# A change to a kernel

A Trainium2 kernel in raw Bass. Each change is traced through the code before it is run; then its result is given, and at the end why.

## The inputs

From the reference program:

~~~python
D_MODEL = 1024
BATCH = 1
SEQ = 256
DEPTH = 2
N_A_LAYERS = DEPTH // 2
N_B_LAYERS = DEPTH - N_A_LAYERS
PLE_DIM = 256
DN_ALPHA = (2.0 * DEPTH) ** 0.25
DN_BETA = (8.0 * DEPTH) ** -0.25
NORM_EPS = 1e-5
ML_HEADS = 8
ML_QK_DIM = D_MODEL // (2 * ML_HEADS)
ML_V_DIM = D_MODEL // ML_HEADS
ML_CHUNK = 64
ML_Q_END = ML_HEADS * ML_QK_DIM
ML_K_END = 2 * ML_HEADS * ML_QK_DIM
ML_V_END = ML_K_END + ML_HEADS * ML_V_DIM
ML_I_END = ML_V_END + ML_HEADS
ML_F_END = ML_I_END + ML_HEADS
ML_IN_COLS = ML_F_END + D_MODEL
MLA_HEADS = 8
MLA_NOPE_DIM = 128
MLA_ROPE_DIM = 64
MLA_V_DIM = 128
MLA_KV_RANK = 256
MLA_Q_RANK = 384
ROPE_THETA = 10000.0
ATTN_BLOCK = 128
PEER_HEADS = 8
PEER_N_KEYS = 128
PEER_N_EXPERTS = PEER_N_KEYS * PEER_N_KEYS
PEER_KEY_DIM = 256
PEER_HALF = PEER_KEY_DIM // 2
PEER_TOPK = 16
PEER_BLOCK = 128
DEPTH_2 = 1
HEAD_DIM = 64
NSA_HEADS = 8
NSA_KV_HEADS = 2
NSA_GROUP = NSA_HEADS // NSA_KV_HEADS
CMP_BLOCK = 32
CMP_STRIDE = 16
CMP_HIDDEN = 256
def setup_inputs(seed=0):
    out = dict(first_inputs(seed))
    for name, value in second_inputs(seed + 1).items():
        if name != "x":
            out[name + "_2"] = value
    return out
def setup_inputs(seed=0):
    import zlib
    import numpy as np
    out = dict(_drawn_inputs(seed))
    spreads = {}
    factors = {'a_hn_g': 3.746,
     'kv_norm_g': 7.147,
     'b_q_norm_g': 8.0,
     'cmp_pos_k_2': 48.537,
     'cmp_b1_k_2': 200.0,
     'cmp_pos_v_2': 3.539,
     'cmp_b1_v_2': 28.634,
     'conv_b_2': 5.374,
     'conv_ln_g_2': 2.997,
     'conv_ln_b_2': 8.0,
     'gla_b_alpha_2': 8.0,
     'gla_norm_g_2': 4.3,
     'ple_norm_g_2': 25.849,
     'cmp_w1_k_2': 2.677}
    for name, (base, spread) in spreads.items():
        noise = np.random.default_rng([zlib.crc32(name.encode()), seed]).standard_normal(out[name].shape)
        drawn = base * np.exp(spread * noise) if base else spread * noise
        out[name] = jnp.asarray(drawn.astype(out[name].dtype))
    for name, factor in factors.items():
        out[name] = (out[name] * factor).astype(out[name].dtype)
    return out
~~~

## The kernel

This version passes the check below. Parts that the changes do not touch are left out, as marked.

~~~python
import math
from contextlib import ExitStack
import concourse.bass as bass
import numpy as np
from concourse import mybir
F32 = mybir.dt.float32
I32 = mybir.dt.int32
U32 = mybir.dt.uint32
ALU = mybir.AluOpType
ACT = mybir.ActivationFunctionType
AX = mybir.AxisListType
P = 128
T = 256
TT = T // P
D = 1024
# ... lines 16 to 20 left out
EPS1, EPS2 = 1e-5, 1e-6
# ... lines 22 to 29 left out
CC, CW = 256, 31
GH, GK, GV, GR, GCH = 4, 128, 256, 16, 64
# ... lines 32 to 44 left out
def constants():
# ... lines 46 to 62 left out
    at, where = 0, {}
# ... lines 64 to 67 left out
def build(nc, a, consts, cwhere, scratch, out):
    ctx = ExitStack()
    with ctx:
# ... lines 71 to 78 left out
        Y = sb("Y", [P, TT, D])
# ... lines 80 to 85 left out
        def con(name, rows_=P):
            at, n = cwhere[name]
            return CN[0:rows_, at:at + n]
        ident = con("ident")
# ... lines 90 to 95 left out
        def tick(name, n=1):
            S(name)
            count[name] += n
            return sems[name], n
        def now(name):
            return S(name), count[name]
        def nth(name, n):
            return S(name), base.get(name, 0) + n
        chain = {nc.vector: "dve_step", nc.scalar: "act_step", nc.gpsimd: "pool_step"}
        jobs, numbered = {}, [0]
        def job(name):
            jobs[name] = numbered[0]
            numbered[0] += 1
            return result(name)
        def result(name):
            return bank[jobs[name] % 8]
        def turn(name):
            return jobs[name] // 8 + 1
        def bank_ready(name):
            return S(f"bank_ready{jobs[name] % 8}")
        def bank_free(name):
            return S(f"bank_free{jobs[name] % 8}")
# ... lines 118 to 148 left out
        for tt in range(TT):
# ... lines 150 to 152 left out
        for tt in range(TT):
# ... lines 154 to 181 left out
        mm, tr = nc.tensor.matmul, nc.tensor.transpose
        def mul(out_, lhsT, rhs, start, stop):
            return mm(out_, lhsT, rhs, start=start, stop=stop, skip_group_check=True)
        BOTH = tuple(range(TT))
# ... lines 186 to 205 left out
        def copy(e, o, i, scale=None):
            if e is nc.scalar:
                return nc.scalar.activation(o, i, ACT.Copy, scale=scale or 1.0)
            if scale:
                return nc.vector.tensor_scalar(o, i, scale, None, ALU.mult)
            return nc.vector.tensor_copy(o, i)
# ... lines 212 to 233 left out
        V = nc.vector
        A = nc.scalar
        G = nc.gpsimd
        def pool_power(name_in, n_in, name_out, cells):
            G.wait_ge(*nth(name_in, n_in))
            at, _ = cwhere["minus_half"]
# ... lines 240 to 265 left out
        def dve_layer_norm(src, dst, g, b, eps, key, done, tiles=BOTH, root=False):
            n = src.shape[2]
            for tt in tiles:
                pieces = max(1, n // 512)
                for c in range(pieces):
                    w = n // pieces
                    V.bn_stats(stat[:, 16 + 6 * c:22 + 6 * c], src[:, tt, c * w:(c + 1) * w]).then_inc(*tick("dve_step"))
                    V.wait_ge(*now("dve_step"))
                V.bn_aggr(stat[:, 4 * tt:4 * tt + 2], stat[:, 16:16 + 6 * pieces]).then_inc(*tick("dve_step"))
                V.wait_ge(*now("dve_step"))
                V.tensor_scalar(stat[:, 8 + tt:9 + tt], stat[:, 4 * tt + 1:4 * tt + 2], eps, None, ALU.add).then_inc(*tick(key + "_var"))
                V.wait_ge(*now(key + "_var"))
            if root:
                V.wait_ge(*nth(key + "_root", 1))
                dve_rstd(stat[:, 8 + tiles[0]:9 + tiles[-1]], stat[:, 48 + tiles[0]:49 + tiles[-1]])
            else:
                V.wait_ge(*nth(key + "_rstd", 1))
            for tt in tiles:
                V.scalar_tensor_tensor(src[:, tt, :], src[:, tt, :], stat[:, 4 * tt:4 * tt + 1], g, ALU.subtract, ALU.mult).then_inc(*tick("dve_step"))
                V.wait_ge(*now("dve_step"))
                V.scalar_tensor_tensor(dst[:, tt, :], src[:, tt, :], stat[:, 8 + tt:9 + tt], b, ALU.mult, ALU.add).then_inc(*tick(done))
                V.wait_ge(*now(done))
# ... lines 288 to 330 left out
        PE = nc.tensor
# ... lines 332 to 342 left out
        small_at, at = {}, 0
# ... lines 344 to 359 left out
        def small(k):
            at, n = small_at[k]
            return SMALL[:, at:at + n]
# ... lines 363 to 388 left out
        def mlstm(block, st):
# ... lines 390 to 532 left out
            def _(dve):
# ... lines 534 to 564 left out
                for i in range(MH + 2):
# ... lines 566 to 573 left out
                    if i >= 2:
                        h = i - 2
                        V.wait_ge(*nth("h_rstd", h + 1))
                        V.scalar_tensor_tensor(NMR[:, h, :], MV2[:, h, :, 0], -1.0, VR[:, h, :], ALU.mult, ALU.mult).then_inc(*tick("head_stats"))
                    if 1 <= i <= MH:
# ... lines 579 to 588 left out
                        V.tensor_scalar(Y[:, 0, h * MV:(h + 1) * MV], n2[:, 0, 0:MV], DN[:, h, 0:1], None, ALU.mult).then_inc(*tick("dve_step"))
                        V.tensor_scalar(Y[:, 1, h * MV:(h + 1) * MV], n2[:, 1, 0:MV], DN[:, h, 1:2], None, ALU.mult).then_inc(bank_free(f"n{h}"), 1)
                        V.wait_ge(bank_free(f"n{h}"), turn(f"n{h}"))
                        for tt in range(TT):
                            V.bn_stats(BST[:, tt, :], Y[:, tt, h * MV:(h + 1) * MV]).then_inc(*tick("dve_step"))
# ... lines 594 to 598 left out
                V.wait_ge(*nth("head_normed", MH * TT))
                for tt in range(TT):
                    V.tensor_tensor(Y[:, tt, :], Y[:, tt, :], OG[:, tt, :], ALU.mult).then_inc(*tick("y_ready"))
# ... lines 602 to 676 left out
        def weigh(block, st, n):
            l, tt, _ = passes[n]
            @block.scalar
            def _(act):
                A.wait_ge(*nth("dots_done", 1))
                A.activation(ACTV[:, tt, :], ACTV[:, tt, :], ACT.Gelu).then_inc(*tick("gelu_done"))
                A.activation(Y[:, tt, :], X[:, tt, :], ACT.Copy, scale=ALPHA).then_inc(*tick("gelu_done"))
                A.wait_ge(*now("gelu_done"))
            @block.vector
            def _(dve):
# ... lines 687 to 689 left out
                V.wait_ge(*nth("gelu_done", 2))
# ... lines 691 to 704 left out
        def peer_route(block, st, l, tiles, tag):
# ... lines 706 to 759 left out
            def _(act):
                for g in range(4):
                    A.wait_ge(bank_ready(f"kt{g}"), turn(f"kt{g}"))
                    b = result(f"kt{g}")
                    copy(A, KEYT[:, 4 * g:4 * g + 4, :], b[:, :].rearrange("p (k n) -> p k n", k=4)).then_inc(bank_free(f"kt{g}"), 1)
                take_turn(A, "xt", XT, [(tt, g) for tt in tiles for g in range(2)])
                for e in range(4):
                    for i in range(len(tiles)):
# ... lines 768 to 770 left out
                        for x, tt in enumerate(tiles[:-1]):
                            copy(A, QP[tt][:, c, :], b[:, :, x * P:(x + 1) * P]).then_inc(*tick("act_step"))
                        copy(A, QP[tiles[-1]][:, c, :], b[:, :, (len(tiles) - 1) * P:]).then_inc(bank_free(f"q{e}{i}"), 1)
                for x, tt in enumerate(tiles):
                    A.wait_ge(*nth("top_shifted", x + 1))
# ... lines 776 to 778 left out
            def _(dve):
                def best8(source, vals, idxs, at, ks):
                    for k in ks:
                        V.max(vals[:, k, at:at + 8], source(k)).then_inc(*tick("dve_step"))
                    V.wait_ge(*now("dve_step"))
                    for k in ks:
                        V.max_index(idxs[:, k, at:at + 8], vals[:, k, at:at + 8], source(k)).then_inc(*tick("dve_step"))
# ... lines 786 to 789 left out
                for tt in tiles:
# ... lines 791 to 858 left out
                    V.wait_ge(*nth("gate_exp", tiles.index(tt) + 1))
# ... lines 860 to 867 left out
        def embed(block, st, src, gate_key, proj_key, which, before=None, tiles=BOTH):
# ... lines 869 to 901 left out
            def _(act):
                for tt in tiles:
                    A.wait_ge(bank_ready(f"pt{tt}"), turn(f"pt{tt}"))
                    b = result(f"pt{tt}")
                    copy(A, PTT[:, :, tt * P:(tt + 1) * P], b[:, 0:T].rearrange("p (k t) -> p k t", k=2)).then_inc(bank_free(f"pt{tt}"), 1)
                if before:
                    before[0]()
                for cb in range(2):
                    for tt in tiles:
                        A.wait_ge(bank_ready(f"p{cb}{tt}"), turn(f"p{cb}{tt}"))
                        copy(A, PW[:, tt, cb * 512:cb * 512 + 512], result(f"p{cb}{tt}")[:, :]).then_inc(bank_free(f"p{cb}{tt}"), 1)
# ... lines 913 to 935 left out
        def mla(block, st, tt, KNT, VM, KRT):
# ... lines 937 to 961 left out
            def _(pe):
# ... lines 963 to 970 left out
                pe.wait_ge(*nth("latents_ready", 1))
# ... lines 972 to 976 left out
                tr(b[0:ROPE, KVR:KVR + P], KRR[:, 0, :], ident).then_inc(bank_ready("ckt"), 1)
# ... lines 978 to 1011 left out
                for e in range(2):
                    pe.wait_ge(*nth("q_rotated", e + 1))
# ... lines 1014 to 1021 left out
                for i in range(AH + 2):
                    if i < AH:
# ... lines 1024 to 1029 left out
                        mul(b[:, n - P:n], ident, con("mask_q"), False, True).then_inc(bank_ready(f"s{h}"), 1)
# ... lines 1031 to 1059 left out
            def _(act):
                take_turn(A, "xt", XT, [(tt, 0), (tt, 1)])
                A.wait_ge(*nth("angles", 1))
                A.activation(TRIG[:, :, :], ANG[:, :, :], ACT.Sin).then_inc(*tick("trig"))
                A.wait_ge(*now("trig"))
                for i, (name, c, dst) in enumerate((("ck", KVR + ROPE, CK), ("cq", QR, CQ))):
                    A.wait_ge(bank_ready(name), turn(name))
                    copy(A, dst[:, :], result(name)[:, 0:c]).then_inc(bank_free(name), 1)
# ... lines 1068 to 1074 left out
                copy(A, CKT[:, :, :], b[:, 0:KVR].rearrange("p (k t) -> p k t", k=2)).then_inc(*tick("act_step"))
                copy(A, KRT[:, t], b[0:ROPE, KVR:KVR + P]).then_inc(bank_free("ckt"), 1)
                A.wait_ge(bank_ready("cqt"), turn("cqt"))
                copy(A, CQT[:, :, :], result("cqt")[:, 0:QR].rearrange("p (k t) -> p k t", k=3)).then_inc(bank_free("cqt"), 1)
                quad = lambda b: b[:, :].rearrange("p (k t) -> p k t", k=4)
                for i in range(2):
                    A.wait_ge(bank_ready(f"kn{i}"), turn(f"kn{i}"))
                    copy(A, KNT[:, 4 * i:4 * i + 4, t], quad(result(f"kn{i}"))).then_inc(bank_free(f"kn{i}"), 1)
                for hb in range(2):
                    A.wait_ge(bank_ready(f"vv{hb}"), turn(f"vv{hb}"))
                    copy(A, VM[:, tt, hb * 512:hb * 512 + 512], result(f"vv{hb}")[:, :]).then_inc(bank_free(f"vv{hb}"), 1)
                for e in range(2):
                    A.wait_ge(bank_ready(f"qn{e}"), turn(f"qn{e}"))
                    copy(A, QNT[:, 4 * e:4 * e + 4, :], quad(result(f"qn{e}"))).then_inc(bank_free(f"qn{e}"), 1)
                for e in range(2):
                    A.wait_ge(bank_ready(f"qrt{e}"), turn(f"qrt{e}"))
                    copy(A, QRT[:, 4 * e:4 * e + 4, :], quad(result(f"qrt{e}"))[0:ROPE]).then_inc(bank_free(f"qrt{e}"), 1)
                for h in range(AH):
                    A.wait_ge(bank_ready(f"s{h}"), turn(f"s{h}"))
                    b = result(f"s{h}")
                    A.wait_ge(*nth("max_ready", h + 1))
# ... lines 1096 to 1098 left out
                    if h >= 1:
# ... lines 1100 to 1103 left out
                        copy(A, PRT[g % 2][:, :], result(f"t{g}")[:, 0:n]).then_inc(bank_free(f"t{g}"), 1)
# ... lines 1105 to 1107 left out
                copy(A, PRT[g % 2][:, :], result(f"t{g}")[:, 0:n]).then_inc(bank_free(f"t{g}"), 1)
# ... lines 1109 to 1111 left out
            def _(dve):
# ... lines 1113 to 1115 left out
                V.tensor_scalar(ANG[:, 0, :], con("freq"), POSF[:, 0:1], None, ALU.mult).then_inc(*tick("dve_step"))
# ... lines 1117 to 1150 left out
                V.wait_ge(*nth("trig", 1))
# ... lines 1152 to 1156 left out
                V.wait_ge(*nth("latent_sq", 2))
# ... lines 1158 to 1162 left out
                V.wait_ge(*nth("latent_root", 1))
                dve_rstd(MS[:, 0:2], MS[:, 2:4])
                V.scalar_tensor_tensor(CK[:, 0:KVR], CK[:, 0:KVR], MS[:, 0:1], small("kv_norm_g"), ALU.mult, ALU.mult).then_inc(*tick("dve_step"))
                V.wait_ge(*now("dve_step"))
                V.scalar_tensor_tensor(CQ[:, :], CQ[:, :], MS[:, 1:2], small("b_q_norm_g"), ALU.mult, ALU.mult).then_inc(*tick("latents_ready"))
# ... lines 1168 to 1176 left out
                for i in range(AH + 2):
# ... lines 1178 to 1186 left out
                    if i >= 2:
# ... lines 1188 to 1192 left out
                        V.tensor_scalar(Y[:, tt, h * AV:(h + 1) * AV], result(f"o{h}")[:, 0:AV], RS[:, h:h + 1], None, ALU.mult).then_inc(bank_free(f"o{h}"), 1)
# ... lines 1194 to 1197 left out
                dve_layer_norm(Y, X, rows[0][:, 0, :], rows[0][:, 1, :], EPS1, "b_ln", "x_ready", tiles=(tt,), root=True)
        def dve_rms(key, g):
            dve_mean_square(key, D, EPS2)
            for tt in range(TT):
                V.scalar_tensor_tensor(Y[:, tt, :], X[:, tt, :], stat[:, 12 + tt:13 + tt], g, ALU.mult, ALU.mult).then_inc(*tick("h_ready"))
# ... lines 1203 to 1211 left out
                KCMP = sb("KCMP", [P, NKV * NCMP], F32, st)
# ... lines 1213 to 1217 left out
        def mixers_in(block, st, QT, KS, VS, NG, KCMP, VCMP, BIAS):
# ... lines 1219 to 1224 left out
            SGC = sb("SGC", [P, 2, T], F32, st)
            CH = sb("CH", [P, 2, CW - 1 + T], F32, st)
            CACC = sb("CACC", [P, 2, T], F32, st)
            CV = sb("CV", [P, TT, CC], F32, st)
            CV2 = SGC
            GAT = sb("GAT", [GR, T], F32, st)
            LX = sb("LX", [P, TT, GK], F32, st)
            LA = sb("LA", [P, TT, GK], F32, st)
# ... lines 1233 to 1236 left out
            QG = sb("QG", [P, T], F32, st)
            KG = sb("KG", [P, T], F32, st)
            KDC = sb("KDC", [P, T], F32, st)
            KDT = sb("KDT", [P, TT, GK], F32, st)
            QBD = sb("QBD", [P, TT, GH, P], F32, st)
            AM = sb("AM", [P, TT, GH, P], F32, st)
            STB = sb("STB", [P, 3, GV], F32, st)
            GVS = sb("GVS", [P, TT, GV], F32, st)
            GRS = sb("GRS", [P, TT, GV], F32, st)
            GO = sb("GO", [P, TT, GV], F32, st)
            GSQ = CACC
            GST = sb("GST", [P, TT * GH], F32, st)
            DK, DV = GK // GH, GV // GH
            NCH = T // GCH
            @block.tensor
            def _(pe):
                b = job("bvec")
                if turn("bvec") > 1:
                    PE.wait_ge(bank_free("bvec"), turn("bvec") - 1)
                mul(b[0:NH, 0:384], RELB[:, :], con("onehot", BUCKETS), True, True).then_inc(bank_ready("bvec"), 1)
                b = job("post")
                if turn("post") > 1:
                    PE.wait_ge(bank_free("post"), turn("post") - 1)
                for k in range(2):
                    last = tr(b[:, k * 16:(k + 1) * 16], CPOS[:, k, :], ident[0:CB // 2, 0:CB // 2])
                last.then_inc(bank_ready("post"), 1)
                b = job("cwt")
                if turn("cwt") > 1:
                    PE.wait_ge(bank_free("cwt"), turn("cwt") - 1)
                for k in range(2):
                    last = tr(b[:, k * 32:k * 32 + CW], CONVW[:, k * P:(k + 1) * P], ident[0:CW, 0:CW])
                last.then_inc(bank_ready("cwt"), 1)
                pe_turn(PE, "xt", Y, "h_ready")
# ... lines 1270 to 1297 left out
                w = slot_of("n_in4")
                pe_colpair(PE, w, "gqk", XT, [0, 128])
                for tt in range(TT):
                    pe_rows(PE, w, f"gv{tt}", XT, tt, 256, 256)
                weight_read("n_in4", "gv1")
                pe.wait_ge(*landed("n_in5"))
                w = slot_of("n_in5")
                pe_colpair(PE, w, "ga", XT, [0], GR)
                for tt in range(TT):
                    pe_rows(PE, w, f"gr{tt}", XT, tt, GR, 256)
                weight_read("n_in5", "gr1")
                pe.wait_ge(bank_free("ga"), turn("ga"))
                for tt in range(TT):
                    b = job(f"la{tt}")
# ... lines 1312 to 1318 stand in the diff
                    b = job(f"hid{k}")
                    if turn(f"hid{k}") > 1:
                        PE.wait_ge(bank_free(f"hid{k}"), turn(f"hid{k}") - 1)
                    for t2 in range(2):
                        for j in range(CB // 2):
# ... lines 1324 to 1337 stand in the diff
                if turn("kcmp") > 1:
                    PE.wait_ge(bank_free("kcmp"), turn("kcmp") - 1)
                for t2 in range(2):
                    last = mul(b[0:HD, 0:NKV * NCMP], W2[:, 0, t2, :], HID[:, 0, t2, :], t2 == 0, t2 == 1)
                last.then_inc(bank_ready("kcmp"), 1)
                b = job("vcmp")
                if turn("vcmp") > 1:
                    PE.wait_ge(bank_free("vcmp"), turn("vcmp") - 1)
                for g in range(NKV):
# ... lines 1347 to 1395 stand in the diff
                A.wait_ge(bank_ready("post"), turn("post"))
                b = result("post")
                copy(A, POST[:, :, :], b[:, 0:32].rearrange("p (k j) -> p k j", k=2)).then_inc(bank_free("post"), 1)
                A.wait_ge(bank_ready("cwt"), turn("cwt"))
                b = result("cwt")
                copy(A, CWT[:, :, 0:CW], b[:, 0:64].rearrange("p (k j) -> p k j", k=2)[:, :, 0:CW]).then_inc(bank_free("cwt"), 1)
                take_turn(A, "xt", XT, [(0, 0), (1, 0)])
                for i in range(2):
                    A.wait_ge(bank_ready(f"nq{i}"), turn(f"nq{i}"))
                    b = result(f"nq{i}")
                    copy(A, QT[:, 2 * i:2 * i + 2, :], pair(b), HD ** -0.5).then_inc(bank_free(f"nq{i}"), 1)
                def spread(dst, src, name):
                    for head in range(NKV):
                        for half in range(2):
                            ins = copy(A, dst(slice(HD * half, HD * half + HD), head), src(slice(HD * head, HD * head + HD)))
                            if (head, half) == (1, 1):
                                ins.then_inc(bank_free(name), 1)
                            else:
                                ins.then_inc(*tick("act_step"))
# ... lines 1415 to 1417 left out
                for s in range(2):
# ... lines 1419 to 1421 left out
                    for tt in range(TT):
                        A.wait_ge(bank_ready(f"vs{s}{tt}"), turn(f"vs{s}{tt}"))
                        b = result(f"vs{s}{tt}")
                        if s == 1:
                            A.activation(NG[:, tt, :, :].rearrange("p h n -> p (h n)"), b[:, 128:152], ACT.Sigmoid).then_inc(*tick("act_step"))
                            A.wait_ge(*now("act_step"))
                        copy(A, VS[:, s, tt, :], b[:, 0:128]).then_inc(bank_free(f"vs{s}{tt}"), 1)
# ... lines 1429 to 1433 left out
                copy(A, QG[:, :], b[:, 0:T], DK ** -0.5).then_inc(*tick("act_step"))
                copy(A, KG[:, :], b[:, T:2 * T]).then_inc(bank_free("gqk"), 1)
                for tt in range(TT):
                    A.wait_ge(bank_ready(f"gv{tt}"), turn(f"gv{tt}"))
                    b = result(f"gv{tt}")
                    copy(A, GVS[:, tt, :], b[:, 0:GV]).then_inc(bank_free(f"gv{tt}"), 1)
                A.wait_ge(bank_ready("ga"), turn("ga"))
                b = result("ga")
                copy(A, GAT[:, :], b[0:GR, 0:T]).then_inc(bank_free("ga"), 1)
                for tt in range(TT):
                    A.wait_ge(bank_ready(f"gr{tt}"), turn(f"gr{tt}"))
                    b = result(f"gr{tt}")
                    A.activation(GRS[:, tt, :], b[:, 0:GV], ACT.Silu).then_inc(bank_free(f"gr{tt}"), 1)
                logsig_steps(LA[:, :, :], "decay")
                A.wait_ge(bank_ready("gb"), turn("gb"))
                b = result("gb")
                copy(A, BS[:, :], b[:, 0:T]).then_inc(*tick("decay_sums"))
                A.wait_ge(*now("decay_sums"))
                A.activation(E1[:, :], b[:, 0:T], ACT.Exp).then_inc(*tick("act_step"))
                A.activation(E2[:, :], b[:, 0:T], ACT.Exp, scale=-1.0).then_inc(*tick("act_step"))
                for c in range(NCH):
                    s = slice(c * GCH, (c + 1) * GCH)
                    ins = A.activation(E3[:, s], b[:, s], ACT.Exp, scale=-1.0, bias=BS[:, (c + 1) * GCH - 1:(c + 1) * GCH])
                    if c < NCH - 1:
# ... lines 1458 to 1463 stand in the diff
                    for t2 in range(2):
                        ins = A.activation(HID[:, k, t2, :], b[:, t2 * 32:t2 * 32 + NKV * NCMP], ACT.Silu, bias=B1[:, k, t2:t2 + 1])
                        if t2 == 0:
# ... lines 1467 to 1472 stand in the diff
                copy(A, KCMP[HD:P, :], b[0:HD, 0:NKV * NCMP]).then_inc(bank_free("kcmp"), 1)
# ... lines 1474 to 1486 stand in the diff
                for c in range(2):
                    V.memset(CH[:, c, 0:CW - 1], 0.0).then_inc(*tick("dve_step"))
                dve_rms("mix", rows[0][:, 2, :])
                V.wait_ge(bank_ready("bvec"), turn("bvec"))
                b = result("bvec")
                V.tensor_tensor(BVEC[:, :], b[0:NH, 0:384], con("future", NH), ALU.add).then_inc(bank_free("bvec"), 1)
                take_turn(V, "xt", XT, [(0, 1), (1, 1)])
                V.wait_ge(bank_free("ck"), turn("ck"))
                V.wait_ge(bank_free("post"), turn("post"))
                for k in range(2):
                    for g in range(NKV):
                        for half in range(2):
                            r = slice(HD * half, HD * half + HD)
                            row = CT[r, k, g, half:half + 1]
# ... lines 1501 to 1510 left out
                for j in range(CW):
                    for c in range(2):
                        x = CH[:, c, j:j + T]
                        if j == 0:
                            ins = V.tensor_scalar(CACC[:, c, :], x, CWT[:, c, 0:1], CONVB[:, c:c + 1], ALU.mult, ALU.add)
                        else:
                            dve.wait_ge(S("dve_step"), count["dve_step"] - 1)
                            ins = V.scalar_tensor_tensor(CACC[:, c, :], x, CWT[:, c, j:j + 1], CACC[:, c, :], ALU.mult, ALU.add)
                        if (j, c) == (CW - 1, 1):
                            ins.then_inc(*tick("conv_ready"))
                            V.wait_ge(*now("conv_ready"))
                        else:
                            ins.then_inc(*tick("dve_step"))
                for tt in range(TT):
                    V.wait_ge(bank_ready(f"la{tt}"), turn(f"la{tt}"))
                    b = result(f"la{tt}")
                    V.tensor_tensor(LX[:, tt, :], b[:, 0:GK], small("gla_b_alpha_2"), ALU.add).then_inc(bank_free(f"la{tt}"), 1)
                V.wait_ge(bank_free("la0"), turn("la0"))
                V.wait_ge(bank_free("la1"), turn("la1"))
                V.scalar_tensor_tensor(LA[:, :, :], LX[:, :, :], -1.0, LX[:, :, :], ALU.mult, ALU.max).then_inc(*tick("decay_abs"))
                V.wait_ge(*now("decay_abs"))
                V.wait_ge(*nth("decay_ln", 1))
                V.scalar_tensor_tensor(LA[:, :, :], LX[:, :, :], 0.0, LA[:, :, :], ALU.min, ALU.subtract).then_inc(*tick("dve_step"))
                V.wait_ge(*now("dve_step"))
                V.tensor_scalar(LA[:, :, :], LA[:, :, :], 1.0 / 16.0, None, ALU.mult).then_inc(*tick("decay_ready"))
                V.wait_ge(*now("decay_ready"))
                V.wait_ge(bank_free("gb"), turn("gb"))
                V.wait_ge(bank_free("gqk"), turn("gqk"))
                V.tensor_tensor(KDC[:, :], KG[:, :], E3[:, :], ALU.mult).then_inc(*tick("k_decayed"))
                V.wait_ge(*now("k_decayed"))
                V.tensor_tensor(KG[:, :], KG[:, :], E2[:, :], ALU.mult).then_inc(*tick("dve_step"))
                V.tensor_tensor(QG[:, :], QG[:, :], E1[:, :], ALU.mult).then_inc(*tick("dve_step"))
                V.wait_ge(*now("dve_step"))
                V.wait_ge(*nth("cleared", 3))
                for h in range(GH):
                    r = slice(DK * h, DK * h + DK)
                    ins = V.tensor_copy(QBD[r, :, h, :], QG[r, :].rearrange("p (t q) -> p t q", t=TT))
                    if h < GH - 1:
                        ins.then_inc(*tick("dve_step"))
# ... lines 1550 to 1555 stand in the diff
                    b = result(f"at{tt}")
                    V.copy_predicated(AM[:, tt, :, :], mask, b[:, :].rearrange("p (h t) -> p h t", h=GH)).then_inc(bank_free(f"at{tt}"), 1)
                for c in range(NCH - 1):
                    V.wait_ge(bank_ready(f"sd{c}"), turn(f"sd{c}"))
                    b = result(f"sd{c}")
                    end = (c + 1) * GCH - 1
                    for h in range(GH):
                        r, s = slice(DK * h, DK * h + DK), slice(h * DV, (h + 1) * DV)
                        if c == 0:
                            ins = V.tensor_copy(STB[r, 0, s], b[r, s])
                        else:
                            ins = V.scalar_tensor_tensor(STB[r, c, s], STB[r, c - 1, s], E1[r, end:end + 1], b[r, s], ALU.mult, ALU.add)
                        if h == GH - 1:
                            ins.then_inc(bank_free(f"sd{c}"), 1)
                            V.wait_ge(bank_free(f"sd{c}"), turn(f"sd{c}"))
                        else:
# ... lines 1572 to 1582 stand in the diff
                    copy(V, GO[:, tt, :], b[:, 0:GV]).then_inc(bank_free(f"go{tt}"), 1)
                V.wait_ge(bank_free("go0"), turn("go0"))
                V.wait_ge(bank_free("go1"), turn("go1"))
                V.tensor_tensor(GSQ[:, :, :], GO[:, :, :], GO[:, :, :], ALU.mult).then_inc(*tick("dve_step"))
                V.wait_ge(*now("dve_step"))
                heads = lambda x: x[:, :, :].rearrange("p t (h v) -> p (t h) v", v=DV)
                V.tensor_reduce(GST[:, :], heads(GSQ), AX.X, ALU.add).then_inc(*tick("dve_step"))
                V.wait_ge(*now("dve_step"))
                V.tensor_scalar(GST[:, :], GST[:, :], 1.0 / DV, EPS2, ALU.mult, ALU.add).then_inc(*tick("gla_var"))
                V.wait_ge(*now("gla_var"))
                V.wait_ge(*nth("gla_rstd", 1))
                V.tensor_tensor(heads(GO), heads(GO), GST[:, :].unsqueeze(2).broadcast_to([P, TT * GH, DV]), ALU.mult).then_inc(*tick("dve_step"))
                V.wait_ge(*now("dve_step"))
                V.tensor_tensor(GO[:, :, :], GO[:, :, :], small("gla_norm_g_2").unsqueeze(1).broadcast_to([P, TT, GV]), ALU.mult).then_inc(*tick("dve_step"))
# ... lines 1597 to 1599 left out
                V.tensor_tensor(Y[:, :, 768:1024], GO[:, :, :], GRS[:, :, :], ALU.mult).then_inc(*tick("dve_step"))
                V.wait_ge(*now("dve_step"))
                V.wait_ge(*nth("bias_here", 1))
# ... lines 1603 to 1605 left out
                at, _ = cwhere["seen"]
                for tt in range(TT):
                    V.tensor_scalar(NG[:, tt, :, 0], NG[:, tt, :, 0], CN[:, at + tt:at + tt + 1], None, ALU.mult).then_inc(*tick("dve_step"))
                    V.wait_ge(*now("dve_step"))
            @block.gpsimd
            def _(pool):
# ... lines 1612 to 1614 left out
                for t in (QBD, AM, STB):
# ... lines 1616 to 1628 left out
                pool_layer_norm("conv")
                pool_power("gla_var", 1, "gla_rstd", GST[:, :])
        def nsa_attention(block, st, QT, KS, VS, NG, KCMP, VCMP, BIAS):
# ... lines 1632 to 1644 left out
            def _(pe):
                for i in range(NH + 2):
                    if i < NH:
                        h, g = i, i // (NH // NKV)
                        r = slice(HD * (h % 2), HD * (h % 2) + HD)
                        q = QT[r, h // 2, :]
                        b = job(f"s{h}")
# ... lines 1652 to 1657 left out
                        b = job(f"w{h}")
# ... lines 1659 to 1662 left out
                    if 1 <= i <= NH:
                        h = i - 1
                        pe.wait_ge(*nth("probs_ready", h + 1))
                        p = PR[h % 2]
                        b = job(f"ts{h}")
                        if turn(f"ts{h}") > 1:
                            PE.wait_ge(bank_free(f"ts{h}"), turn(f"ts{h}") - 1)
                        for j in range(3):
                            tr(b[:, j * P:(j + 1) * P], p[:, j * P:(j + 1) * P], ident)
                        tr(b[0:NCMP, 384:512], p[:, 384:384 + NCMP], ident).then_inc(bank_ready(f"ts{h}"), 1)
                        b = job(f"tw{h}")
                        if turn(f"tw{h}") > 1:
                            PE.wait_ge(bank_free(f"tw{h}"), turn(f"tw{h}") - 1)
                        for j in range(3):
                            tr(b[:, j * P:(j + 1) * P], p[:, WIN + j * P:WIN + (j + 1) * P], ident)
                        tr(b[0:N0, 384:512], p[:, 384 + NCMP:WIN], ident).then_inc(bank_ready(f"tw{h}"), 1)
                    if i >= 2:
                        h = i - 2
                        g = h // (NH // NKV)
                        v = slice(g * HD, (g + 1) * HD)
                        pe.wait_ge(bank_free(f"ts{h}"), turn(f"ts{h}"))
                        pe.wait_ge(bank_free(f"tw{h}"), turn(f"tw{h}"))
                        b = job(f"o{h}")
# ... lines 1686 to 1695 left out
            def _(act):
                for i in range(NH + 1):
                    if i < NH:
                        h = i
                        A.wait_ge(*nth("max_ready", h + 1))
                        for n, (c, w) in enumerate(groups):
                            ins = A.activation(PR[h % 2][:, c:c + w], PR[h % 2][:, c:c + w], ACT.Exp, bias=MX[:, h, n:n + 1], accum_out=SM[:, h, n:n + 1])
                            if n < 5:
                                ins.then_inc(*tick("act_step"))
# ... lines 1705 to 1707 left out
                    if i >= 1:
# ... lines 1709 to 1713 left out
                        copy(A, PTS[h % 2][:, 0, :], b[:, 0:384]).then_inc(*tick("act_step"))
                        copy(A, PTC[h % 2][:, 0, :], b[0:NCMP, 384:512]).then_inc(bank_free(f"ts{h}"), 1)
            @block.vector
            def _(dve):
                for n in range(6):
                    V.tensor_copy(G6[:, :, n], NG[:, 1 - n % 2, :, branch[n]]).then_inc(*tick("dve_step"))
                for i in range(NH + 2):
# ... lines 1721 to 1740 left out
                    if 1 <= i <= NH:
# ... lines 1742 to 1746 left out
                        copy(V, PTS[h % 2][:, 1, :], b[:, 0:384]).then_inc(*tick("dve_step"))
                        copy(V, PTC[h % 2][0:N0, 1, :], b[0:N0, 384:512]).then_inc(bank_free(f"tw{h}"), 1)
                        V.wait_ge(*nth("probs_ready", h + 1))
# ... lines 1750 to 1753 left out
                    if i >= 2:
# ... lines 1755 to 1761 left out
                        for tt in range(TT):
                            V.tensor_reduce(Y[:, tt, h * HD:(h + 1) * HD], m[:, 1 - tt::2, :].rearrange("p n d -> p d n"), AX.X, ALU.add).then_inc(*tick("dve_step"))
                        V.wait_ge(*now("dve_step"))
        def mixers_out(block, st):
            @block.tensor
            def _(pe):
                pe_turn(PE, "yt", Y, None)
# ... lines 1769 to 1780 left out
            def _(dve):
                take_turn(V, "yt", XT, [(0, 1), (1, 1)])
                for cb in range(2):
                    for tt in range(TT):
                        s = slice(cb * 512, cb * 512 + 512)
# ... lines 1786 to 1792 left out
        def ffn(block, st):
# ... lines 1794 to 1796 left out
            def _(pe):
                pe_turn(PE, "xt", Y, "h_ready")
# ... lines 1799 to 1802 left out
                for e in range(len(ffe) - 1):
# ... lines 1804 to 1806 left out
                    for i in range((ffe[e + 1] - ffe[e]) // P):
                        f = 4 * e + i
                        b = job(f"gu{f}")
# ... lines 1810 to 1833 left out
            def _(act):
                act_squares(X, Y, "ffn_sq", D)
                take_turn(A, "xt", XT, [(0, 0), (1, 0)])
                for f in range(FF // P):
# ... lines 1838 to 1841 left out
                    A.activation(SG[f % 2][:, :], b[:, 0:T], ACT.Silu).then_inc(*tick("silu_done"))
                    A.wait_ge(*now("silu_done"))
            @block.vector
            def _(dve):
# ... lines 1846 to 1848 left out
                for f in range(FF // P):
                    V.wait_ge(*nth("silu_done", f + 1))
# ... lines 1851 to 1875 left out
        def final_norm(block, st):
# ... lines 1877 to 1879 left out
            def _(dve):
                dve_mean_square("fin", D, EPS2)
                for tt in range(TT):
                    V.scalar_tensor_tensor(Y[:, tt, :], X[:, tt, :], stat[:, 12 + tt:13 + tt], rows[1][:, 1, :], ALU.mult, ALU.mult).then_inc(*tick("out_ready"))
# ... lines 1884 to 1913 left out
        phase(last, with_pool=True)
# ... lines 1915 to 1941 left out
~~~

## The check

Each version is built for the chip and then run in the instruction-level simulator with its race detector on. The run must end, and the outputs must be finite and agree with the reference within bounds. A version can fail by a data race, a semaphore race, a deadlock, NaN or inf, wrong values, a read of memory that it has not written, or a refusal by the build. The simulator fills memory that was never written with NaN and refuses most reads of bytes that still belong to an earlier tile.

## Change 1, to the kernel above

~~~diff
--- before.py
+++ after.py
@@ -1312,7 +1312,7 @@
                     if turn(f"la{tt}") > 1:
                         PE.wait_ge(bank_free(f"la{tt}"), turn(f"la{tt}") - 1)
                     mul(b[:, 0:GK], GAT[:, tt * P:(tt + 1) * P], WAL[:, :], True, True).then_inc(bank_ready(f"la{tt}"), 1)
-                for k in range(2):
+                def hidden(k):
                     pe.wait_ge(*landed(f"w1{'kv'[k]}"))
                     w = slot_of(f"w1{'kv'[k]}")
                     pe.wait_ge(*nth("blocks_ready", 4 * (k + 1)))
@@ -1324,14 +1324,58 @@
                             last = mul(b[:, t2 * 32:t2 * 32 + NKV * NCMP], w[:, j, t2 * P:(t2 + 1) * P], FLT[:, k, j, :], j == 0, j == 15)
                     last.then_inc(bank_ready(f"hid{k}"), 1)
                     weight_read(f"w1{'kv'[k]}", f"hid{k}")
-                    if k == 0:
-                        pe.wait_ge(*nth("decay_ready", 1))
-                        b = job("gb")
-                        if turn("gb") > 1:
-                            PE.wait_ge(bank_free("gb"), turn("gb") - 1)
-                        for tt in range(TT):
-                            last = mul(b[:, tt * P:(tt + 1) * P], LA[:, tt, :], con("tri"), True, True)
-                        last.then_inc(bank_ready("gb"), 1)
+                hidden(0)
+                pe.wait_ge(*nth("decay_ready", 1))
+                b = job("gb")
+                if turn("gb") > 1:
+                    PE.wait_ge(bank_free("gb"), turn("gb") - 1)
+                for tt in range(TT):
+                    last = mul(b[:, tt * P:(tt + 1) * P], LA[:, tt, :], con("tri"), True, True)
+                last.then_inc(bank_ready("gb"), 1)
+                pe.wait_ge(*nth("conv_ready", 1))
+                b = job("cvt")
+                if turn("cvt") > 1:
+                    PE.wait_ge(bank_free("cvt"), turn("cvt") - 1)
+                for tt in range(TT):
+                    for c in range(2):
+                        last = tr(b[:, (2 * tt + c) * P:(2 * tt + c + 1) * P], CACC[:, c, tt * P:(tt + 1) * P], ident)
+                last.then_inc(bank_ready("cvt"), 1)
+                pe.wait_ge(*nth("k_decayed", 1))
+                b = job("kdt")
+                if turn("kdt") > 1:
+                    PE.wait_ge(bank_free("kdt"), turn("kdt") - 1)
+                for tt in range(TT):
+                    last = tr(b[:, tt * P:(tt + 1) * P], KDC[:, tt * P:(tt + 1) * P], ident)
+                last.then_inc(bank_ready("kdt"), 1)
+                pe.wait_ge(*nth("q_spread", 1))
+                for tt in range(TT):
+                    b = job(f"at{tt}")
+                    if turn(f"at{tt}") > 1:
+                        PE.wait_ge(bank_free(f"at{tt}"), turn(f"at{tt}") - 1)
+                    mul(b[:, :], KG[:, tt * P:(tt + 1) * P], QBD[:, tt, :, :], True, True).then_inc(bank_ready(f"at{tt}"), 1)
+                pe.wait_ge(bank_free("kdt"), turn("kdt"))
+                pe.wait_ge(bank_free("gv0"), turn("gv0"))
+                pe.wait_ge(bank_free("gv1"), turn("gv1"))
+                for c in range(NCH - 1):
+                    r = slice(GCH * (c % 2), GCH * (c % 2) + GCH)
+                    b = job(f"sd{c}")
+                    if turn(f"sd{c}") > 1:
+                        PE.wait_ge(bank_free(f"sd{c}"), turn(f"sd{c}") - 1)
+                    mul(b[:, 0:GV], KDT[r, c // 2, :], GVS[r, c // 2, :], True, True).then_inc(bank_ready(f"sd{c}"), 1)
+                hidden(1)
+                for tt in range(TT):
+                    pe.wait_ge(bank_free(f"at{tt}"), turn(f"at{tt}"))
+                    pe.wait_ge(*nth("state_ready", 2 * tt + 1))
+                    b = job(f"go{tt}")
+                    if turn(f"go{tt}") > 1:
+                        PE.wait_ge(bank_free(f"go{tt}"), turn(f"go{tt}") - 1)
+                    for h in range(GH):
+                        mul(b[:, h * DV:(h + 1) * DV], AM[:, tt, h, :], GVS[:, tt, h * DV:(h + 1) * DV], h == 0, False)
+                    for c in range(2 * tt, 2 * tt + 2):
+                        if c:
+                            r = GCH * (c % 2)
+                            last = mul(b[r:r + GCH, 0:GV], QG[:, c * GCH:(c + 1) * GCH], STB[:, c - 1, :], False, True)
+                    last.then_inc(bank_ready(f"go{tt}"), 1)
                 pe.wait_ge(bank_free("hid0"), turn("hid0"))
                 pe.wait_ge(bank_free("hid1"), turn("hid1"))
                 b = job("kcmp")
@@ -1347,49 +1391,6 @@
                     for t2 in range(2):
                         last = mul(b[0:NCMP, g * HD:(g + 1) * HD], HID[:, 1, t2, g * NCMP:(g + 1) * NCMP], W2[:, 1, t2, :], t2 == 0, t2 == 1)
                 last.then_inc(bank_ready("vcmp"), 1)
-                pe.wait_ge(*nth("k_decayed", 1))
-                b = job("kdt")
-                if turn("kdt") > 1:
-                    PE.wait_ge(bank_free("kdt"), turn("kdt") - 1)
-                for tt in range(TT):
-                    last = tr(b[:, tt * P:(tt + 1) * P], KDC[:, tt * P:(tt + 1) * P], ident)
-                last.then_inc(bank_ready("kdt"), 1)
-                pe.wait_ge(*nth("q_spread", 1))
-                for tt in range(TT):
-                    b = job(f"at{tt}")
-                    if turn(f"at{tt}") > 1:
-                        PE.wait_ge(bank_free(f"at{tt}"), turn(f"at{tt}") - 1)
-                    mul(b[:, :], KG[:, tt * P:(tt + 1) * P], QBD[:, tt, :, :], True, True).then_inc(bank_ready(f"at{tt}"), 1)
-                pe.wait_ge(bank_free("kdt"), turn("kdt"))
-                pe.wait_ge(bank_free("gv0"), turn("gv0"))
-                pe.wait_ge(bank_free("gv1"), turn("gv1"))
-                for c in range(NCH - 1):
-                    r = slice(GCH * (c % 2), GCH * (c % 2) + GCH)
-                    b = job(f"sd{c}")
-                    if turn(f"sd{c}") > 1:
-                        PE.wait_ge(bank_free(f"sd{c}"), turn(f"sd{c}") - 1)
-                    mul(b[:, 0:GV], KDT[r, c // 2, :], GVS[r, c // 2, :], True, True).then_inc(bank_ready(f"sd{c}"), 1)
-                for tt in range(TT):
-                    pe.wait_ge(bank_free(f"at{tt}"), turn(f"at{tt}"))
-                    pe.wait_ge(*nth("state_ready", 2 * tt + 1))
-                    b = job(f"go{tt}")
-                    if turn(f"go{tt}") > 1:
-                        PE.wait_ge(bank_free(f"go{tt}"), turn(f"go{tt}") - 1)
-                    for h in range(GH):
-                        mul(b[:, h * DV:(h + 1) * DV], AM[:, tt, h, :], GVS[:, tt, h * DV:(h + 1) * DV], h == 0, False)
-                    for c in range(2 * tt, 2 * tt + 2):
-                        if c:
-                            r = GCH * (c % 2)
-                            last = mul(b[r:r + GCH, 0:GV], QG[:, c * GCH:(c + 1) * GCH], STB[:, c - 1, :], False, True)
-                    last.then_inc(bank_ready(f"go{tt}"), 1)
-                pe.wait_ge(*nth("conv_ready", 1))
-                b = job("cvt")
-                if turn("cvt") > 1:
-                    PE.wait_ge(bank_free("cvt"), turn("cvt") - 1)
-                for tt in range(TT):
-                    for c in range(2):
-                        last = tr(b[:, (2 * tt + c) * P:(2 * tt + c + 1) * P], CACC[:, c, tt * P:(tt + 1) * P], ident)
-                last.then_inc(bank_ready("cvt"), 1)
             @block.scalar
             def _(act):
                 act_squares(X, Y, "mix_sq", D)
@@ -1458,6 +1459,9 @@
                         ins.then_inc(*tick("act_step"))
                     else:
                         ins.then_inc(bank_free("gb"), 1)
+                A.wait_ge(bank_ready("kdt"), turn("kdt"))
+                b = result("kdt")
+                copy(A, KDT[:, :, :], b[:, 0:T].rearrange("p (t d) -> p t d", t=TT)).then_inc(bank_free("kdt"), 1)
                 for k in range(2):
                     A.wait_ge(bank_ready(f"hid{k}"), turn(f"hid{k}"))
                     b = result(f"hid{k}")
@@ -1467,6 +1471,10 @@
                             ins.then_inc(*tick("act_step"))
                         else:
                             ins.then_inc(bank_free(f"hid{k}"), 1)
+                A.wait_ge(*nth("conv_normed", TT))
+                for tt in range(TT):
+                    A.activation(Y[:, tt, 512:512 + CC], CV2[:, tt, :], ACT.Silu).then_inc(*tick("act_step"))
+                    A.wait_ge(*now("act_step"))
                 A.wait_ge(bank_ready("kcmp"), turn("kcmp"))
                 b = result("kcmp")
                 copy(A, KCMP[0:HD, :], b[0:HD, 0:NKV * NCMP]).then_inc(*tick("act_step"))
@@ -1474,13 +1482,6 @@
                 A.wait_ge(bank_ready("vcmp"), turn("vcmp"))
                 b = result("vcmp")
                 copy(A, VCMP[:, :, :], b[0:NCMP, 0:NKV * HD].rearrange("p (g d) -> p g d", g=NKV)).then_inc(bank_free("vcmp"), 1)
-                A.wait_ge(bank_ready("kdt"), turn("kdt"))
-                b = result("kdt")
-                copy(A, KDT[:, :, :], b[:, 0:T].rearrange("p (t d) -> p t d", t=TT)).then_inc(bank_free("kdt"), 1)
-                A.wait_ge(*nth("conv_normed", TT))
-                for tt in range(TT):
-                    A.activation(Y[:, tt, 512:512 + CC], CV2[:, tt, :], ACT.Silu).then_inc(*tick("act_step"))
-                    A.wait_ge(*now("act_step"))
             @block.vector
             def _(dve):
                 params_here(dve)
@@ -1550,6 +1551,11 @@
                     else:
                         ins.then_inc(*tick("q_spread"))
                         V.wait_ge(*now("q_spread"))
+                V.wait_ge(bank_ready("cvt"), turn("cvt"))
+                b = result("cvt")
+                copy(V, CV[:, :, :], b[:, :].rearrange("p (t c) -> p t c", t=TT)).then_inc(bank_free("cvt"), 1)
+                V.wait_ge(bank_free("cvt"), turn("cvt"))
+                dve_layer_norm(CV, CV2, small("conv_ln_g_2"), small("conv_ln_b_2"), EPS2, "conv", "conv_normed")
                 mask = con("tri").bitcast(I32).unsqueeze(1).broadcast_to([P, GH, P])
                 for tt in range(TT):
                     V.wait_ge(bank_ready(f"at{tt}"), turn(f"at{tt}"))
@@ -1572,11 +1578,6 @@
                             ins.then_inc(*tick("dve_step"))
                     V.memset(stat[:, 48 + c:49 + c], 0.0).then_inc(*tick("state_ready"))
                     V.wait_ge(*now("state_ready"))
-                V.wait_ge(bank_ready("cvt"), turn("cvt"))
-                b = result("cvt")
-                copy(V, CV[:, :, :], b[:, :].rearrange("p (t c) -> p t c", t=TT)).then_inc(bank_free("cvt"), 1)
-                V.wait_ge(bank_free("cvt"), turn("cvt"))
-                dve_layer_norm(CV, CV2, small("conv_ln_g_2"), small("conv_ln_b_2"), EPS2, "conv", "conv_normed")
                 for tt in range(TT):
                     V.wait_ge(bank_ready(f"go{tt}"), turn(f"go{tt}"))
                     b = result(f"go{tt}")
~~~

### Trace

1. Hunks in order.
 - PE: the loop over `k` becomes `hidden(k)`, called for 0 and 1.
 - PE: `cvt`, `kdt`, `at0/1` and `sd0..2` move between `gb` and `hidden(1)`, and `go0/1` moves between `hidden(1)` and `kcmp`. All PSUM banks after `gb` are renumbered.
 - PE: the old copies after `vcmp` are removed.
 - ACT: the `KDT` copy moves ahead of the `HID` loop.
 - ACT: the `conv_normed` wait with Silu into `Y[:, tt, 512:768]` moves ahead of the `kcmp` copies, and the old copies of both blocks are removed.
 - DVE: the `cvt` copy and `dve_layer_norm(CV, CV2, ...)` move from after the `sd` loop to before the `at` masks.

2. Banks, with `la0` as position 0 (bank numbers relative, mod 8). Before it stand gqk -6, gv0 -5, gv1 -4, ga -3, gr0 -2, gr1 -1. The old order was la0 0, la1 1, hid0 2, gb 3, hid1 4, kcmp 5, vcmp 6, kdt 7, at0 8, at1 9, sd0..2 10..12, go0 13, go1 14, cvt 15. The new order is la0 0, la1 1, hid0 2, gb 3, cvt 4, kdt 5, at0 6, at1 7, sd0 8, sd1 9, sd2 10, hid1 11, go0 12, go1 13, kcmp 14, vcmp 15. Both have 16 jobs, so each bank is used twice and later phases keep their numbers. Every moved job still has exactly one `bank_ready` and one `bank_free` increment.

3. Who frees each reused bank, and can that freeing wait on the reuser?
 - cvt takes gv1's bank: ACT's `GVS` copy, long before.
 - kdt takes ga's bank: ACT's `GAT` copy, already awaited for `la`.
 - at0 and at1 take the banks of gr0 and gr1: ACT's Silu into `GRS`, before `logsig_steps`.
 - sd0 and sd1 take the banks of la0 and la1: DVE's adds.
 - sd2 takes hid0's bank: ACT's `HID` loop with k=0.
 - hid1 takes gb's bank: ACT's last `E3`.
 - go0 takes cvt's bank (DVE copy), go1 kdt's (ACT copy).
 - kcmp and vcmp take the banks of at0 and at1: DVE's `copy_predicated`.

 The notable one is sd2 on hid0. ACT now runs kdt, hid0, hid1, and kdt is produced by PE before any sd. hid0 was issued before `gb`. So ACT reaches hid0 without needing sd2. That closes.

4. Full walk for a cycle, three queues together.
 - PE after hid0 waits `decay_ready`. DVE gives it after conv, `la0/1` and ACT's `decay_ln`.
 - PE emits gb. ACT copies `BS`, E1, E2, E3 and frees gb.
 - PE waits `conv_ready`, which DVE ticked before `decay_ready`, then emits cvt.
 - DVE passes `bank_free("gb")` and ticks `k_decayed`. PE emits kdt and ACT copies it.
 - DVE passes `cleared` 3 and ticks `q_spread`. PE emits at0 and at1.
 - DVE takes cvt, already emitted, and runs the layer norm. It ticks `conv_var` twice and waits `conv_rstd`.
 - DVE then handles at0, at1, sd0, sd1 and sd2.
 - PE's sd needs kdt free, gv0 and gv1 free and the banks of step 3, all on ACT or earlier DVE work.
 - PE's `hidden(1)` needs `landed` of `w1v`, `blocks_ready` 8 and gb free. The block loop for CT stands before conv on DVE, but the exact `blocks_ready` ticks are left out; the DVE printed afterwards does not precede them.
 - go0 needs `state_ready` 1 and go1 needs 3. The DVE loop ticks one per c=0,1,2, so 3 in all.
 - ACT after hid1 waits `conv_normed` 2. DVE ticks that before at0, without needing kcmp. ACT then does kcmp and vcmp.

 No edge points back among the printed lines.

5. GpSimd. Its printed tail is `pool_layer_norm("conv")` and then `pool_power("gla_var", ...)`. Would the earlier conv norm upset that order? DVE now ticks `conv_var` first and `gla_var` after go, which agrees with the Pool order. Lines 1616 to 1628 before it are left out; what they wait on cannot be read. The earlier need for `conv_rstd` matters only if they wait on something after at0, and nothing printed shows that.

6. `CACC`: cvt reads it, and `GSQ = CACC` is written later. The last writer is conv (30,1) with `conv_ready`; (30,0) only ticks `dve_step`. Is (30,0) covered when PE reads? PE has first waited `decay_ready`, and DVE waits on the `dve_step` count after `LA`, a later total that includes (30,0), before ticking it. Covered. The write of `GSQ` follows DVE's own wait on `bank_ready("cvt")`, carried by the last transpose. The Trainium skill on TensorE states that matmuls complete in program order, so all four transposes have read `CACC`.

7. `CV2 = SGC`. The layer norm writes it two stages earlier than before. Do earlier readers of SGC remain? The gate multiply lies in omitted conv setup, ahead of the conv loop. The printed conv loop reads only `CH`, `CWT`, `CONVB` and `CACC`. By then DVE has waited `conv_ready` and several full `dve_step` totals. `CV` has only its copy and this norm, with a wait on `bank_free("cvt")` between. The norm's second instruction ticks `conv_normed` per tile; ACT's wait for TT=2 covers both tiles. Closed.

8. `stat` cells. The norm uses columns 0:2, 4:6, 8:10 and 16:22. The state memsets write 48, 49 and 50. Pool works on the conv variance before `conv_rstd`, and DVE waits for that before using column 8. No later DVE write in the sd loop touches those columns. Moving the norm ahead of the memsets adds no overlap.

9. `Y[:, tt, 512:768]` on ACT. Earlier readers are the `xt` transposes. ACT takes (0,0) and (1,0), and DVE takes (0,1) and (1,1) before conv. `conv_normed` comes after DVE's part, so all four groups have been transposed. DVE's write of Y is 768:1024, disjoint. Closed.

10. `KDT`, `GVS`, `AM`, `STB`, `QG`, `HID`. sd waits kdt free and gv0, gv1. go waits at frees for `AM` and `state_ready` for `STB`; `QG` came before `q_spread`. The `kcmp` products wait hid0 and hid1 frees, still printed after go. Those thresholds may be exceeded because sd2 shares hid0's bank, but its free can only follow hid0's, since PE waited for it. A higher count is therefore no ambiguity.

11. Accumulation flags after renumbering. go's `h == 0` start clears the bank, h=1..3 then overwrite their own columns, and the state products add onto set bits at rows 0:64 or 64:128. The Trainium skill's PSUM page says start clears bits over the bank for the quadrants written, which is the whole output here. hid's second t2 start clears the bits of the finished first half without erasing its data. No two open groups share a bank. sd products on different row halves go to different banks.

12. Python scope. `hidden` binds its own `w`, `b` and `last`. Afterwards `b` is assigned anew in every following job, and `last` in every one that uses it, and `W2` does not use `w`. `weight_read("w1v", "hid1")` is still made after `job("hid1")`, and the weights are still consumed in the order n_in5, w1k, w1v. Operands themselves are unchanged, so no legality question arises.

13. Weighing. The riskiest new relation is sd2 reusing hid0's bank while ACT was reordered. It closes by ACT's order kdt, hid0, hid1, together with PE having emitted hid0 and kdt first. The early `CACC` read closes through `decay_ready`. The leftover doubt is the omitted Pool lines and weight bookkeeping. The forecast is that the moved blocks carry their waits and the version passes.

Verdict before the run: it passes the check (chance of passing: 90 in 100).

### Result

The version failed with a data race.

~~~text
RaceCondition: Single-core race (core 0)
READ(KCMP) without proper synchronization with prior op WRITE(KCMP) which is Activation instruction #288, but this READ is only synchronized with Activation instructions through #287.
Prior Instruction I-8213 : ACT Activation out=[dt.float32@KCMP_set+1920:[[30, 64], [1, 30]]] in=[dt.float32@bank0_set:[[512, 64], [1, 30]], 0, 1, 0] func=ActivationFunctionType.Copy  update:S[bank_free0]++1
Current Instruction I-8550 :  PE Matmult out=[dt.float32@bank4_set+384:[[512, 128], [1, 15]]] in=[dt.float32@KCMP_set+1920:[[30, 64], [1, 15]], dt.float32@QT2_set+65664:[[1024, 64], [1, 128]]] start_tensor_calc=True stop_tensor_calc=True tile_size=(64, 128) tile_position=(64, 0) 
~~~

## Trying a fix

Activation #288 copies `bank0` rows 0:64 into `KCMP[HD:P, :]` (offset 1920 = 64 × 30) and updates only `bank_free0`. PE I-8550 reads that half at tile position (64, 0), an odd head of `nsa_attention`, knowing Activation only through #287. That fits `copy(A, KCMP[0:HD, :], ...)`, which ticks `act_step`; the Silu wait before it covers less. The phase hand-over likely rests on `act_step`; its lines are left out. Formerly both Silu ticks followed the `kcmp` and `vcmp` copies; moving that block ahead left #288 and the `VCMP` copy behind the last tick. The repair needs an awaited `act_step` tick after both. Returning just the Silu block supplies it, and also covers the last PE products.

~~~diff
--- before.py
+++ after.py
@@ -1472,8 +1472,4 @@
                         else:
                             ins.then_inc(bank_free(f"hid{k}"), 1)
-                A.wait_ge(*nth("conv_normed", TT))
-                for tt in range(TT):
-                    A.activation(Y[:, tt, 512:512 + CC], CV2[:, tt, :], ACT.Silu).then_inc(*tick("act_step"))
-                    A.wait_ge(*now("act_step"))
                 A.wait_ge(bank_ready("kcmp"), turn("kcmp"))
                 b = result("kcmp")
@@ -1483,4 +1479,8 @@
                 b = result("vcmp")
                 copy(A, VCMP[:, :, :], b[0:NCMP, 0:NKV * HD].rearrange("p (g d) -> p g d", g=NKV)).then_inc(bank_free("vcmp"), 1)
+                A.wait_ge(*nth("conv_normed", TT))
+                for tt in range(TT):
+                    A.activation(Y[:, tt, 512:512 + CC], CV2[:, tt, :], ACT.Silu).then_inc(*tick("act_step"))
+                    A.wait_ge(*now("act_step"))
             @block.vector
             def _(dve):
~~~

The two Silu ticks again follow both compression copies, so a phase hand-over on `act_step` covers `KCMP`, `VCMP` and, through the wait for `bank_ready("vcmp")`, the last PE products. Tick totals stay the same. `conv_normed` needs neither copy, so no cycle appears, and nothing printed overwrites `CV2` meanwhile. The PE, DVE and `KDT` moves remain. The residual risk is another hand-over in left-out lines that relied on the old PE ending, `cvt`; that weighs little. Chance of passing: 88 in 100.

The patched version passed the check.

The run confirms that returning the Silu block behind both copies cures the race; the patched version was not run on a chip. It gives up only the early Silu. The lines of the hand-over are left out, but the message supports the guess: #287, the `KCMP[0:HD, :]` copy just before #288, ticks only `act_step`, no wait printed in `mixers_in` covers that tick, and PE is still synchronized with it. The patch restores ticks and wait together, so its run does not separate them. "The repair needs an awaited `act_step` tick after both" is too strict: a PE wait on `bank_free` of `kcmp` before the read would order the reported pair as well.

## Why change 1 failed

The rule is that a write that another engine reads, here in a later block, needs a wait between the two that covers its completion. The Trainium skill's PSUM page states that an update attached to an engine instruction fires on completion, while the sequencer waits only for dispatch. Before the change, the Silu ticks and `A.wait_ge(*now("act_step"))` closed ACT's stream behind both copies. Without a wait that covers #288, a chip could read stale `KCMP`; this was not run.

The trace in hindsight. Step 10 checked `KDT`, `GVS`, `AM`, `STB`, `QG` and `HID`, all read inside this block, and never asked who reads `KCMP` and `VCMP` afterwards. Step 4's walk ended with "ACT then does kcmp and vcmp" and did not follow those copies past the block. Step 13 forecast that "the moved blocks carry their waits". They did, and the copies left behind lost the later `act_step` ticks and the wait that had covered them.

The printed diff showed it. The removed ACT lines end in `A.wait_ge(*now("act_step"))` just before `@block.vector`; the new last ACT line is the `VCMP` copy with only `.then_inc(bank_free("vcmp"), 1)`. No later job in the block reuses those two banks, so nothing printed there waits for those frees. `KCMP` is passed as an argument to both `mixers_in` and `nsa_attention`, so its reader lies beyond the block.

The patched version puts the closing ticks and wait back. The bank recount in steps 2 and 3 holds.

To carry over. When a block of instructions moves away from the end of an engine's stream, check whether its final tick or wait also covered earlier writes that another engine reads later, and whether each of those writes still has a completion wait before the reader.
